# A change to a kernel

A Trainium2 kernel in Tile. Each change is traced through the code before it is run; then its result is given, and at the end why.

## The inputs

From the reference program:

~~~python
D_MODEL = 1024
BATCH = 1
SEQ = 256
DEPTH = 2
N_MIXERS = 2
N_LAYERS_A = (DEPTH + 1) // 2
N_LAYERS_B = DEPTH // 2
A_HEADS = 16
A_HEAD_DIM = D_MODEL // A_HEADS
A_GROUPS = ((128, 1), (512, 4), (2048, 16))
A_N_GROUPS = len(A_GROUPS)
A_PAD = A_GROUPS[-1][0]
Q_BLOCK = 128
B_INNER = 2 * D_MODEL
B_HEADS = 4
B_HEAD_DIM = B_INNER // B_HEADS
B_CONV = 4
B_QKV_BLOCK = 4
B_CHUNK = 128
D_FF = 4 * D_MODEL
PLE_DIM = 256
EPS = 1e-6
NEG_INF = -1e30
kernel_name = 'hybrid_dilated_attn_mlstm_trunk'
_first_inputs = setup_inputs
~~~

The reference program's inputs, by name, type and shape:

~~~text
x: float32 [1, 256, 1024]
p: float32 [2, 1, 256, 256]
a_norm: float32 [1, 1024]
a_w_qkv: float32 [1, 1024, 9216]
a_q_gain: float32 [1, 3, 64]
a_k_gain: float32 [1, 3, 64]
a_w_o: float32 [1, 1024, 1024]
b_norm: float32 [1, 1024]
b_w_up: float32 [1, 1024, 4096]
b_conv_w: float32 [1, 4, 2048]
b_conv_b: float32 [1, 2048]
b_w_q: float32 [1, 512, 4, 4]
b_w_k: float32 [1, 512, 4, 4]
b_w_v: float32 [1, 512, 4, 4]
b_w_gate: float32 [1, 6144, 8]
b_b_gate: float32 [1, 8]
b_h_gain: float32 [1, 2048]
b_skip: float32 [1, 2048]
b_w_down: float32 [1, 2048, 1024]
mlp_norm: float32 [2, 1024]
mlp_w1: float32 [2, 1024, 4096]
mlp_w2: float32 [2, 4096, 1024]
ple_norm: float32 [2, 1024]
ple_w_gate: float32 [2, 1024, 1024]
ple_w_proj: float32 [2, 256, 1024]
~~~

## The kernel

This version passes the check below. Parts that the changes do not touch are left out, as marked.

~~~python
from contextlib import ExitStack
import numpy as np
import concourse.bass as bass
import concourse.bacc as bacc
import concourse.tile as tile
from concourse import mybir
from concourse.bass_utils import run_bass_kernel_spmd
F32 = mybir.dt.float32
F32R = mybir.dt.float32r
I32 = mybir.dt.int32
AF = mybir.ActivationFunctionType
ALU = mybir.AluOpType
AX = mybir.AxisListType
PSUM = bass.MemoryType.PSUM
D, S, P = 1024, 256, 128
KT = D // P
FF = 4 * D
NI = 2 * D
H, HD = 16, 64
GROUPS = ((128, 1), (512, 4), (2048, 16))
BH = 4
EPS = 1e-6
BIG = 1e30
RSQRT_MAGIC = 1597463007.0
UC = 2048
HU = 512
SC = 384
PI = np.array([16 * c + 4 * b + a for a in range(4) for b in range(4) for c in range(16)])
def _blocks(no, ks, singles=0):
    n = no - singles
    os = [(o, o + 1) for o in range(0, n, 2)] + [(o,) for o in range(n, no)]
    return [(b, list(ks)) for b in os]
def _qkv():
    out = []
    for qt in range(4):
        out += [(qt, ("qk", g)) for g in range(3)] + [(qt, ("v", 0))]
        if qt % 2 == 0:
            out.append((qt, ("v", 2)))
    return out
def _tiles(blocks):
    return [(o, k) for b, ks in blocks for k in ks for o in b]
B_PROJ = _blocks(8, range(2))
B_WOA = _blocks(8, range(6))
B_WOB = _blocks(8, range(6, 8), 2)
B_W1 = _blocks(32, range(8))
B_W2 = _blocks(8, range(32), 8)
B_GATE = _blocks(8, range(8), 2)
B_XM = _blocks(16, range(8))
B_Z = _blocks(4, range(8))
B_WD = (_blocks(8, range(8)), _blocks(8, range(8), 2))
SEQ = {}
UNITS = []
def _add(name, n):
    SEQ[name] = len(UNITS)
    UNITS.extend([name] * n)
_add("qkv", 36)
# ... lines 57 to 63 left out
CORE = (("z0", 2), ("z1", 2), ("z2", 2), ("z3", 2), ("wd0", 4), ("proj1", 1), ("wd1", 4))
# ... lines 65 to 69 left out
NU = len(UNITS)
PCOL = {}
# ... lines 72 to 76 left out
NP = _pc
RCOL = {"wkr": (0, 256), "g0": (256, 512), "g1": (768, 512), "g2": (1280, 512)}
NR = 1792
CCOL = {"tri": (0, 128), "mA": (128, 256), "m32": (384, 32)}
NC_ = 416
# ... lines 82 to 97 left out
def build(tc, a):
    nc = tc.nc
    ctx = ExitStack()
    with ctx:
        _build(ctx, tc, nc, a)
def _build(ctx, tc, nc, a):
    def pool(n, b=1, c=ctx, **k):
        if "space" not in k:
            k["reuse_waits"] = "tile"
        return c.enter_context(tc.tile_pool(name=n, bufs=b, **k))
    base = pool("base")
    rawp, hip, lop = pool("raw", 3), pool("hi", 3 * UC // HU), pool("lo", 3 * UC // HU)
    psa = pool("psa", 3, space=PSUM)
# ... lines 111 to 115 left out
    mm = nc.tensor.matmul
    raw, hi, lo = {}, {}, {}
    def dma(u):
        if u < NU:
            raw[u] = rawp.tile([P, UC], F32, name="raw")
            nc.sync.dma_start(raw[u], a["w"][u])
    def split(u, c, back=None):
        if u >= NU:
            return
        n = u, c * 512 // HU
        if c * 512 % HU == 0:
            hi[n] = hip.tile([P, HU], F32R, name="hi")
            lo[n] = lop.tile([P, HU], F32R, name="lo")
        s = slice(c * 512, c * 512 + 512)
        d = slice(c * 512 % HU, c * 512 % HU + 512)
        with tc.high_priority(offset=-(BACK if back is None else back)):
            act(hi[n][:, d], raw[u][:, s], AF.Copy)
            dve.tensor_tensor(lo[n][:, d], raw[u][:, s], hi[n][:, d], op=ALU.subtract)
    def weights(u, c, w):
        n, c = (u, c // HU), c % HU
        return hi[n][:, c:c + w], lo[n][:, c:c + w]
    CH = 512
    WARM = 9
    BACK = 100
    LQ, LS, LD = 7, 11, 4
    fill = {}
    clock = [0]
    ahead = [7]
    lead = [LQ]
    LV = 6
    LT = 3
    PX = 30
    SA = 2
    SB = 6
    DF = 3
    GT, HS, HO = (4, 6, 7), (6, 12, 18, 24), (0, 2, 5, 7)
    ST0 = 3.5
    ST1 = 1
    TQ = 4
    TA = (12, 7)
    def at(slot, f, *args):
        fill.setdefault(slot, []).append((f, args))
    def open_slot():
        u, c = divmod(clock[0], 4)
        while ahead[0] < clock[0] + lead[0]:
            ahead[0] += 1
            split(*divmod(ahead[0], 4))
        if c == 0:
            dma(u + LD)
        return u, c
    def close_slot():
        for f, args in fill.pop(clock[0], []):
            f(*args)
        clock[0] += 1
    xctx0 = ExitStack()
    x = pool("x0", c=xctx0, side="right").tile([P, KT, S], F32, name="x")
    prm = base.tile([P, NP], F32, name="prm")
    ident = base.tile([P, P], F32, name="ident")
    ones = base.tile([P, P], F32, name="ones")
    dve.memset(ones, 1.0)
    nc.sync.dma_start(prm, a["prm"])
    for u in range(2):
        raw[u] = rawp.tile([P, UC], F32, name="raw")
        for j in range(4):
            if u == 0:
                nc.sync.dma_start(x[:, 2 * j:2 * j + 2], a["x"][:, 2 * j:2 * j + 2])
            nc.sync.dma_start(raw[u][:, j * 512:(j + 1) * 512], a["w"][u, :, j * 512:(j + 1) * 512])
    nc.sync.dma_start(ident, a["eye"])
    first = base.tile([P, 1], F32, name="first")
    act(first, ones[:, 0:1], AF.Exp)
    warm = psm.tile([P, 512], F32, name="sm")
    for _ in range(WARM):
        mm(warm[:, 0:128], ones, ones, start=True, stop=True)
    def pr(n):
        o, w = PCOL[n]
        return prm[:, o:o + w]
    hA = [base.tile([P, KT, S], F32R, name=f"h{n}") for n in "hl"]
    sqp = pool("sq", 2)
    class Stats:
        def __init__(self):
            self.n = 0
        def add(self, xp):
            t = sqp.tile([P, 512], F32, name="sqa" if self.n == 0 else "sqt", bufs=1)
            act(t, xp.rearrange("p a b -> p (a b)"), AF.Square)
            if self.n == 0:
                self.acc = t
            else:
                dve.tensor_tensor(self.acc, self.acc, t, op=ALU.add)
            self.n += 1
        def total(self):
            self.s = sqp.tile([P, S], F32, name="ssum", bufs=1)
            dve.tensor_tensor(self.s, self.acc[:, 0:256], self.acc[:, 256:512], op=ALU.add)
            self.ps = psm.tile([P, 512], F32, name="sm")
            for b in range(2):
                mm(self.ps[:, 256 + b:257 + b], self.s[:, b * P:(b + 1) * P], ones[:, 0:1], start=True, stop=True)
        def ms_eps(self):
            v = sqp.tile([P, 2], F32, name="v")
            dve.tensor_scalar(v, self.ps[:, 256:258], 1.0 / D, EPS, op0=ALU.mult, op1=ALU.add)
            return v
    def rsqrt(y, v, shape):
        t = sqp.tile(shape, F32, name="rt")
        dve.tensor_scalar(y.bitcast(I32), v.bitcast(I32), -0.5, RSQRT_MAGIC, op0=ALU.mult, op1=ALU.add)
        for _ in range(3):
            dve.tensor_tensor(t, y, y, op=ALU.mult)
            dve.scalar_tensor_tensor(t, t, -0.5, v, op0=ALU.mult, op1=ALU.mult)
            dve.scalar_tensor_tensor(y, t, 1.5, y, op0=ALU.add, op1=ALU.mult)
    def spread(ps, col, out):
        dg = sqp.tile([P, 2, P], F32, name="dg", bufs=1)
        for b in range(2):
            dve.tensor_scalar(dg[:, b], ident, col[:, b:b + 1], None, op0=ALU.mult)
        for b in range(2):
            mm(ps[:, b * P:(b + 1) * P], ones, dg[:, b], start=True, stop=True)
        act(out, ps[:, 0:256], AF.Copy)
    def scaled(h, k, xk, g):
        act(h[0][:, k], xk, AF.Copy, scale=g[:, k:k + 1])
        dve.scalar_tensor_tensor(h[1][:, k], xk, g[:, k:k + 1], h[0][:, k], op0=ALU.mult, op1=ALU.subtract)
    def rstd_rows(st, power):
        rb = sqp.tile([P, S], F32, name="rb")
        def finish():
            v = st.ms_eps()
            r = sqp.tile([P, 2], F32, name="r")
            if power == 2:
                dve.reciprocal(r, v)
            else:
                rsqrt(r, v, [P, 2])
            spread(st.ps, r, rb)
        at(clock[0] + SA, st.total)
        at(clock[0] + SB, finish)
        return rb
    def stream(blocks, rhs, done, defer=0):
        i = 0
        for os, ks in blocks:
            n = len(os)
            acc = psa.tile([P, n, S], F32, name="acc")
            for k in ks:
                for q, o in enumerate(os):
                    if i % 4 == 0:
                        u, c = open_slot()
                    wh, wl = weights(u, (i % 16) * P, P)
                    h, l = rhs(k)
                    first, last = k == ks[0] and q == 0, k == ks[-1]
                    mm(acc[:, q], wh, h, start=first, stop=False, skip_group_check=n > 1)
                    mm(acc[:, q], wh, l, start=False, stop=False, skip_group_check=n > 1)
                    mm(acc[:, q], wl, h, start=False, stop=last, skip_group_check=n > 1)
                    if last and q == n - 1:
                        if defer and i < 16:
                            at(clock[0] + defer, done, os, acc)
                        else:
                            done(os, acc)
                    if i % 4 == 3:
                        close_slot()
                    i += 1
    def from_h(h):
        return lambda k: (h[0][:, k], h[1][:, k])
    actx = ExitStack()
    atp = pool("attn", c=actx)
    nd = atp.tile([P, 2, SC], F32, name="nd")
    nc.sync.dma_start(nd, a["nd"].rearrange("p (b n) -> p b n", b=2))
    dma(2)
    dma(3)
# ... lines 276 to 284 left out
    hW = [atp.tile([P, KT, P], F32R, name=f"hW{n}") for n in "hl"]
    epsx = atp.tile([P, 2], F32, name="epsx")
    rx = atp.tile([P, 4], F32, name="rx")
    kg = atp.tile([P, 3], F32, name="kg")
    kgain = atp.tile([P, 3, 8], F32, name="kgain")
# ... lines 290 to 292 left out
    def first_stats():
        st.total()
        sw = atp.tile([P, P], F32, name="sw")
        dve.tensor_copy(sw[:, 0:64], st.s[:, 192:256])
        dve.tensor_copy(sw[:, 64:128], st.s[:, 0:64])
        for n, t in ((2, st.s[:, 64:192]), (3, sw)):
            mm(st.ps[:, 256 + n:257 + n], t, ones[:, 0:1], start=True, stop=True)
        v = atp.tile([P, 4], F32, name="v4")
        dve.tensor_scalar(v, st.ps[:, 256:260], 1.0 / D, EPS, op0=ALU.mult, op1=ALU.add)
        dve.tensor_scalar(epsx, v[:, 0:2], EPS, None, op0=ALU.mult)
        rsqrt(rx, v, [P, 4])
    def wrap():
        for n in range(2):
            act(hW[n][:, :, 0:64], hA[n][:, :, 192:256], AF.Copy)
            act(hW[n][:, :, 64:128], hA[n][:, :, 0:64], AF.Copy)
    at(0, first_stats)
    at(8, wrap)
    pj = base.tile([P, KT, S], F32, name="pj")
    rep = pj.rearrange("p a b -> p (a b)")[:, 0:NR]
    mcomp = base.tile([P, 16, 4], F32, name="mcomp")
    wgX = base.tile([P, 16, 8], F32, name="wgX")
    wgM = base.tile([P, 16, 8], F32, name="wgM")
    def small_products():
        nc.sync.dma_start(rep, a["rep"])
        wq, wk, wv = (pr(n).rearrange("p (k j) -> p k j", j=4) for n in ("wq", "wk", "wv"))
        t2 = atp.tile([P, 16, 8], F32, name="t2")
        def contract(out, w, name, n, add=None):
            o, c = RCOL[name]
            r = rep[:, o:o + c].rearrange("p (k n j) -> p k n j", n=n, j=4)
            t = atp.tile([P, 16, 8, 4], F32, name="ct")[:, :, :n]
            for k in range(0, 16, 8):
                nc.gpsimd.tensor_tensor(t[:, k:k + 8], w[:, k:k + 8, None, :].to_broadcast([P, 8, n, 4]),
                                        r[:, k:k + 8], op=ALU.mult)
            for j in range(2):
                nc.gpsimd.tensor_tensor(t[:, :, :, j], t[:, :, :, j], t[:, :, :, j + 2], op=ALU.add)
            nc.gpsimd.tensor_tensor(out, t[:, :, :, 0], t[:, :, :, 1], op=ALU.add)
            if add is not None:
                nc.gpsimd.tensor_tensor(add, add, out, op=ALU.add)
        for n, c in enumerate(((mcomp, wq, "wkr", 4), (wgX, wq, "g0", 8), (t2, wk, "g1", 8, wgX), (wgM, wv, "g2", 8))):
            at(clock[0] + 4 * n + 1, contract, *c)
    at(44, small_products)
    oT = [atp.tile([P, KT, S], F32R, name=f"oT{n}") for n in "hl"]
    QT, KTt, VT = {}, {}, {}
    STAT = {}
    def qk_stats(b, acc):
        sq = atp.tile([P, 8, HD], F32, name="sqh")
        act(sq, acc.rearrange("p (h d) -> p h d", d=HD), AF.Square)
        if b == 0:
            STAT["ss"] = atp.tile([P, 2, 8], F32, name="ss", bufs=2)
        dve.tensor_reduce(STAT["ss"][:, b], sq, axis=AX.X, op=ALU.add)
    def qk_norm(accs):
        v = atp.tile([P, 2, 8], F32, name="vqk", bufs=2)
        dve.scalar_tensor_tensor(v, STAT["ss"], 1.0 / HD, epsx[:, :, None].to_broadcast([P, 2, 8]), op0=ALU.mult, op1=ALU.add)
        f = atp.tile([P, 2, 8], F32, name="fqk", bufs=2)
        rsqrt(f, v, [P, 2, 8])
        n = atp.tile([P, 2, 512], F32, name="nqk")
        for b in range(2):
            dve.tensor_tensor(n[:, b].rearrange("p (h d) -> p h d", d=HD), accs[b].rearrange("p (h d) -> p h d", d=HD),
                              f[:, b, :, None].to_broadcast([P, 8, HD]), op=ALU.mult)
        return n
    def qk_turn(qt, g, ty, n):
        ps = pst.tile([P, 2, S], F32, name="tp")
# ... lines 355 to 357 left out
        t = [atp.tile([P, 2, S], F32R if g == 0 else F32, name=f"t{ty}{g}{n}", bufs=2) for n in ("hl" if g == 0 else "h")]
# ... lines 359 to 370 left out
    def v_tile(qt, g):
        n, c = (0, 2) if g == 0 else (1, 4)
        if (qt, n) not in VT:
            VT[qt, n] = atp.tile([P, c, 256], F32, name=f"v{n}", bufs=1 + n)
        return VT[qt, n]
    def v_out(qt, g, b, acc):
        vt = v_tile(qt, g)
        if g == 0:
            act(vt[:, b], acc, AF.Copy, scale=rx[:, b:b + 1])
            return
        c = 2 * b + (g == 2)
        n = b + 2 * (g == 2)
        for r, c4 in ((slice(0, 64), c), (slice(64, 128), (c + 1) % 4)):
            act(vt[r, c4], acc[r], AF.Copy, scale=rx[r, n:n + 1])
    def qkv_block(qt, what, g):
        u0 = clock[0] // 4
        accs = []
        for i in range(8):
            open_slot()
            for j in (2 * i, 2 * i + 1):
                b, k = divmod(j, 8)
                if k == 0:
                    pl, nm = (pss, "sc") if qt == 0 and g == 0 and what == "qk" and b == 0 else (psa, "acc")
                    accs.append(pl.tile([P, 512], F32, name=nm))
                wh, wl = weights(u0 + k // 4, k % 4 * 512, 512)
                if (what, g) == ("v", 2):
                    hh, hl = (t[:, k] for t in hW) if b else (t[:, k, 64:192] for t in hA)
                else:
                    hh, hl = (t[:, k, b * P:(b + 1) * P] for t in hA)
                mm(accs[b], hh, wh, start=(k == 0), stop=False)
                mm(accs[b], hh, wl, start=False, stop=False)
                mm(accs[b], hl, wh, start=False, stop=(k == 7))
                if k == 7:
                    if what == "qk":
                        qk_stats(b, accs[b])
                    elif g == 0:
                        v_out(qt, 0, b, accs[b][:, 0:256])
                        v_out(qt, 1, b, accs[b][:, 256:512])
                    else:
                        v_out(qt, 2, b, accs[b][:, 0:256])
# ... lines 411 to 416 left out
    INST = {}
    def scores(qt, i):
# ... lines 419 to 421 left out
        two = [(slice(r * HD, r * HD + HD), pss.tile([P, 512], F32, name="sc")[:, 0:SC]) for r in range(2)]
        for q, k, first, last in ((qh, kh, True, False), (qh, kl, False, False), (ql, kh, False, True)):
# ... lines 424 to 432 left out
        for r in range(2):
            j, ps = 2 * pair + r, two[r][1]
            sc = atp.tile([P, SC], F32, name="scs", bufs=2)
            m = atp.tile([P, 4], F32, name="m", bufs=8)
# ... lines 437 to 441 left out
    def turn(qt, i):
        pe, m = INST[qt, i]
        dve.reciprocal(m[:, 3:4], m[:, 2:3])
        dve.tensor_scalar(pe, pe, m[:, 3:4], None, op0=ALU.mult)
        ps = pst.tile([P, 2, S], F32, name="tp")
        psf = ps.rearrange("p a b -> p (a b)")[:, 0:SC]
        for k in range(3):
            nc.tensor.transpose(psf[:, k * P:(k + 1) * P], pe[:, k * P:(k + 1) * P], ident)
        pt = atp.tile([P, SC], F32, name="pt", bufs=4)
        act(pt, psf, AF.Copy)
        INST[qt, i] = pt
    OS = {}
    def values(qt, i):
        pair, b = divmod(i, 2)
        if i == 0:
            OS[qt] = psm.tile([P, 2, S], F32, name="sm")
# ... lines 458 to 461 left out
        for n in range(2):
            for out, cols, pt in two:
                mm(out, VT[qt, 0][:, n, cols], pt[:, n * P:(n + 1) * P], start=(n == 0), stop=False, skip_group_check=True)
        for e in range(2):
            c = slice(64 * e, 64 * e + 64)
            for out, cols, pt in two:
                mm(out[:, c], VT[qt, 1][:, 2 * b + e, cols], pt[:, 256 + 64 * e:320 + 64 * e], start=False, stop=True,
                   skip_group_check=True)
    def heads_done(qt):
        k = slice(2 * qt, 2 * qt + 2)
        act(oT[0][:, k], OS[qt], AF.Copy)
        dve.tensor_tensor(oT[1][:, k], OS[qt], oT[0][:, k], op=ALU.subtract)
    def attend(qt, t0, step):
        for i in range(4):
            at(t0 + int((2 * i + 1) * step) + LV, values, qt, i)
        for i in range(4):
            for r in range(2):
                at(t0 + int((2 * i + r) * step) + LT, turn, qt, 4 * (i // 2) + 2 * r + i % 2)
        for i in range(4):
            at(t0 + int(2 * i * step), scores, qt, i)
        at(t0 + int(7 * step) + LV + 1, heads_done, qt)
    for qt, (what, g) in _qkv():
        if (what, g) == ("v", 0):
            attend(qt, clock[0] + TA[qt % 2], ST0 if qt < 3 else ST1)
        qkv_block(qt, what, g)
    lead[0] = LS
    def proj(layer, p, tags):
        ptile = p.tile([P, 2, S], F32, name="pT", tag=tags[0])
        nc.sync.dma_start(ptile, a["p"][layer])
        ph = [p.tile([P, 2, S], F32R, name=f"pT{n}", tag=tags[n]) for n in (1, 2)]
        def prep():
            act(ph[0], ptile, AF.Copy)
            dve.tensor_tensor(ph[1], ptile, ph[0], op=ALU.subtract)
        return prep, ph
    prep, ph = proj(0, atp, ("n0", "n1", "sqh"))
    prep()
    def span(os):
        return slice(os[0], os[-1] + 1)
    def proj_done(os, acc):
        act(pj[:, span(os)], acc, AF.Copy)
    stream(B_PROJ, from_h(ph), proj_done)
    def add_x(os, acc):
        with tc.high_priority(offset=PX):
            dve.tensor_tensor(x[:, span(os)], x[:, span(os)], acc, op=ALU.add)
    stream(B_WOA, from_h(oT), add_x)
    def next_h(os, h, g, stats, xx):
        for k in os:
            scaled(h, k, xx[:, k], pr(g))
        if os[-1] % 2:
            stats.add(xx[:, os[-1] - 1:os[-1] + 1])
    mst = Stats()
    def wob_done(os, acc):
        add_x(os, acc)
        next_h(os, hA, "gM0", mst, x)
    stream(B_WOB, from_h(oT), wob_done)
    actx.close()
    def mlp(layer, xx, h1, mst, hid, tmp, h2, g2, gst):
        def mid(os, acc):
            u = tmp.tile([P, 2, S], F32, name="u", bufs=2)
            act(u, acc, AF.Relu)
            s = tmp.tile([P, 2, S], F32, name="s", bufs=2)
            dve.tensor_tensor(s, u, u, op=ALU.mult)
            act(hid[0][:, span(os)], u, AF.Square)
            dve.tensor_tensor(hid[1][:, span(os)], s, hid[0][:, span(os)], op=ALU.subtract)
        r2 = rstd_rows(mst, 2)
        stream(B_W1, from_h(h1), mid)
        def fin(os, acc):
            t = tmp.tile([P, 2, S], F32, name="u", bufs=2)[:, 0]
            o = os[0]
            dve.tensor_tensor(t, acc[:, 0], r2, op=ALU.mult)
            dve.tensor_tensor(xx[:, o], xx[:, o], t, op=ALU.add)
            next_h(os, h2, g2, gst, xx)
        stream(B_W2, from_h(hid), fin)
    def gate(layer, h2, gst, tmp, finish):
        rb = rstd_rows(gst, 1)
        def done(os, acc):
            n = len(os)
            t = tmp.tile([P, 2, S], F32, name="u", bufs=2)[:, 0:n]
            dve.tensor_tensor(t, acc, rb[:, None, :].to_broadcast([P, n, S]), op=ALU.mult)
            g = tmp.tile([P, 2, S], F32, name="s", bufs=2)[:, 0:n]
            act(g, t, AF.Sigmoid)
            dve.tensor_tensor(t, g, pj[:, span(os)], op=ALU.mult)
            finish(os, t)
        stream(B_GATE, from_h(h2), done, DF)
    mctx = ExitStack()
    mp = pool("mlp0", c=mctx)
    hid = [mp.tile([P, 32, S], F32R, name=f"hid{n}") for n in "hl"]
    hgp = pool("hG", c=xctx0, side="right")
    hG = [hgp.tile([P, KT, S], F32R, name=f"hG{n}") for n in "hl"]
    gst = Stats()
    mlp(0, x, hA, mst, hid, mp, hG, "gP0", gst)
    mctx.close()
    xp1 = pool("x1")
    xn = xp1.tile([P, KT, S], F32, name="xn")
    hB = [xp1.tile([P, KT, S], F32R, name=f"hB{n}") for n in "hl"]
    mctx = ExitStack()
    mp = pool("gate0", c=mctx)
    ust = Stats()
    def finish0(os, t):
        for k, o in enumerate(os):
            dve.tensor_tensor(xn[:, o].rearrange("p (c b a) -> p a b c", c=16, b=4, a=4),
                              x[:, o].rearrange("p (a b c) -> p a b c", a=4, b=4, c=16),
                              t[:, k].rearrange("p (a b c) -> p a b c", a=4, b=4, c=16), op=ALU.add)
        next_h(os, hA, "gB", ust, xn)
    gate(0, hG, gst, mp, finish0)
    mctx.close()
    xctx0.close()
    x = xn
    lctx = ExitStack()
    lp = pool("lstm", c=lctx)
    cst = lp.tile([P, NC_], F32, name="cst")
    nc.sync.dma_start(cst, a["cst"])
    def cs(n):
        o, w = CCOL[n]
        return cst[:, o:o + w]
    xc = lp.tile([P, 16, S], F32, name="xc")
    V = lp.tile([P, 2, 16, 136], F32, name="V")
    SM = [lp.tile([P, 400], F32, name=f"S{h}") for h in range(4)]
    xctx = ExitStack()
    xp_ = pool("lstm_x", c=xctx)
# ... lines 582 to 584 left out
    urb = [rstd_rows(ust, 1)]
    U = {}
    def block_diag(k):
        bm = xp_.tile([P, P], F32, name="bm", bufs=4)
        bv = xp_.tile([P, 136], F32, name="bv", bufs=4)
        for t, w in ((bm, mcomp), (bv, wvc)):
            nc.gpsimd.tensor_tensor(t[:, 0:128].rearrange("p (n j) -> p n j", j=4),
                                    m32[:, :, None].to_broadcast([P, 32, 4]),
                                    w[:, k, None, :].to_broadcast([P, 32, 4]), op=ALU.mult)
        nc.gpsimd.tensor_copy(bv[:, 128:136], wgM[:, k])
        return bm, bv
    def v_proj(k, xm, bv):
        ps = pst.tile([P, 2, S], F32, name="tp")
        for b in range(2):
            mm(ps[:, b, 0:136], xm[:, k % 2, b * P:(b + 1) * P], bv, start=True, stop=True)
        act(V[:, :, k], ps[:, :, 0:136], AF.Copy)
    def u_proj(j, bms):
        h, kk = divmod(2 * j, 4)
        if kk == 0:
            U[h] = xp_.tile([P, 4, 264], F32, name="ut", bufs=2)
            nc.gpsimd.tensor_copy(U[h][:, :, 256:264], wgX[:, 4 * h:4 * h + 4])
        ps = pst.tile([P, 2, S], F32, name="tp")
        for i in range(2):
            mm(ps[:, i], bms[i], xc[:, 2 * j + i], start=True, stop=True)
        act(U[h][:, kk:kk + 2, 0:256], ps, AF.Copy)
    gacc = lp.tile([P, 2, 8], F32, name="gacc")
    def s_mat(h):
        ps = pss.tile([P, 512], F32, name="sc")
        for k in range(4):
            mm(ps[:, 0:264], xc[:, 4 * h + k, 0:128], U[h][:, k, :], start=(k == 0), stop=(k == 3))
        for k in range(4):
            mm(ps[:, 264:400], xc[:, 4 * h + k, 128:256], U[h][:, k, 128:264], start=(k == 0), stop=(k == 3))
        act(SM[h], ps[:, 0:400], AF.Copy)
        with tc.high_priority(offset=-200):
            for k in range(4 * h, 4 * h + 4):
                act(xc[:, k], xc[:, k], AF.Copy, scale=pr("sk")[:, k:k + 1])
        for b, c in ((0, 256), (1, 392)):
            dve.tensor_tensor(gacc[:, b], SM[h][:, c:c + 8], pr("bg") if h == 0 else gacc[:, b], op=ALU.add)
    def xm_done(os, acc):
        o = os[0]
        j = o // 2
        xm = xp_.tile([P, 2, S], F32, name="xm", bufs=3)
        dve.tensor_tensor(xm, acc, urb[0][:, None, :].to_broadcast([P, 2, S]), op=ALU.mult)
        y = xp_.tile([P, 2, S], F32, name="y", bufs=2)
        for i in range(2):
            act(y[:, i], xm[:, i], AF.Identity, scale=cw[:, o + i, 3:4], bias=pr("cb")[:, o + i:o + i + 1])
        for s in range(1, 4):
            for i in range(2):
                dve.scalar_tensor_tensor(y[:, i, s:], xm[:, i, :S - s], cw[:, o + i, 3 - s:4 - s], y[:, i, s:],
                                         op0=ALU.mult, op1=ALU.add)
        act(xc[:, o:o + 2], y, AF.Silu)
        bds = [block_diag(o + i) for i in range(2)]
        t = clock[0]
        at(t + 2, v_proj, o, xm, bds[0][1])
        at(t + 2, v_proj, o + 1, xm, bds[1][1])
        at(t + 4, u_proj, j, [b[0] for b in bds])
        if j % 2:
            at(t + 6, s_mat, j // 2)
    stream(B_XM, from_h(hA), xm_done, DF)
    gates = lp.tile([P, 2, 8], F32, name="gates")
    ai = lp.tile([P, 2, 4], F32, name="ai")
    em = lp.tile([P, 2, 4], F32, name="em")
    Mrow = lp.tile([4, S], F32, name="Mrow")
    gt = lambda n: lp.tile([P, 2, 4], F32, name=n)
    SMALL = {}
    def gates_a():
        vg = lp.tile([P, 2, 8], F32, name="vg")
# ... lines 652 to 657 left out
        act(e, af, AF.Exp, scale=-1.0)
# ... lines 659 to 670 left out
    def gates_b():
        lf = SMALL["lf"]
        ps = psm.tile([P, 512], F32, name="sm")
        mm(ps[:, 0:4], cs("tri"), lf[:, 0], start=True, stop=True)
        mm(ps[:, 4:8], ones, lf[:, 0], start=True, stop=False)
        mm(ps[:, 4:8], cs("tri"), lf[:, 1], start=False, stop=True)
        bs = gt("bs")
        dve.tensor_copy(bs.rearrange("p b h -> p (b h)"), ps[:, 0:8])
        dve.tensor_tensor(ai, gates[:, :, 0:4], bs, op=ALU.subtract)
        SMALL["bs"], SMALL["ps"] = bs, ps
    def gates_c():
        ps = SMALL["ps"]
        for b in range(2):
            nc.tensor.transpose(ps[0:4, 16 + b * P:16 + (b + 1) * P], ai[:, b], ident)
        arow = lp.tile([4, S], F32, name="arow")
        dve.tensor_copy(arow, ps[0:4, 16:16 + S])
        dve.tensor_tensor_scan(Mrow, arow, arow, -3e38, ALU.max, ALU.max)
    def gates_d():
        ps = SMALL["ps"]
        for b in range(2):
            nc.tensor.transpose(ps[:, 300 + 4 * b:304 + 4 * b], Mrow[:, b * P:(b + 1) * P], ident[0:4, 0:4])
        mt = gt("mt")
        dve.tensor_tensor(mt.rearrange("p b h -> p (b h)"), ps[:, 300:308],
                          SMALL["bs"].rearrange("p b h -> p (b h)"), op=ALU.add)
        act(em, mt, AF.Exp, scale=-1.0)
    at(clock[0] + 6, gates_a)
    SZ, HEAD = {}, {}
    zp = None
    def decay(h):
        ps = pst.tile([P, 2, S], F32, name="tp")
        mm(ps[:, 0], ident[0:4, h:h + 1].to_broadcast([4, P]), Mrow, start=True, stop=True)
        w = zp.tile([P, 384], F32, name="w", bufs=2)
# ... lines 703 to 707 left out
        p = zp.tile([P, 384], F32, name="p", bufs=2)
# ... lines 709 to 712 left out
    def memory(h):
        p = HEAD[h]["p"]
        sm = psm.tile([P, 512], F32, name="sm")
        mm(sm[:, 256:257], p[:, 0:128], ones[:, 0:1], start=True, stop=True)
        mm(sm[:, 257:258], p[:, 128:256], ones[:, 0:1], start=True, stop=False)
        mm(sm[:, 257:258], p[:, 256:384], ones[:, 0:1], start=False, stop=True)
        nums = []
        ss = None
        for j in range(2):
            ps = pss.tile([P, 512], F32, name="sc")
            for i in range(2):
                k = 4 * h + 2 * j + i
                mm(ps[:, i * S:(i + 1) * S], V[:, 0, k, 0:128], p[:, 0:256], start=True, stop=False)
                mm(ps[:, i * S + 128:(i + 1) * S], V[:, 1, k, 0:128], p[:, 256:384], start=False, stop=True)
            nums.append(ps)
            t = zp.tile([P, 512], F32, name=f"nsq{j}")
            act(t, ps, AF.Square)
            if j == 0:
                ss = t
            else:
                dve.tensor_tensor(ss, ss, t, op=ALU.add)
        s1 = zp.tile([P, S], F32, name="s1")
        dve.tensor_tensor(s1, ss[:, 0:256], ss[:, 256:512], op=ALU.add)
        HEAD[h].update(sm=sm, nums=nums, s1=s1)
    def factor(h):
# ... lines 738 to 740 left out
        dd, v, f = (zp.tile([P, 2], F32, name=n) for n in ("dd", "vv", "ff"))
        dve.scalar_tensor_tensor(dd, sm[:, 256:258], -1.0, em[:, :, h], op0=ALU.mult, op1=ALU.max)
        dve.tensor_tensor(dd, sm[:, 256:258], dd, op=ALU.max)
        dve.scalar_tensor_tensor(dd, dd, EPS, dd, op0=ALU.mult, op1=ALU.mult)
        dve.scalar_tensor_tensor(v, sm[:, 258:260], BH / NI, dd, op0=ALU.mult, op1=ALU.add)
        rsqrt(f, v, [P, 2])
        fb = zp.tile([P, S], F32, name="fb")
        spread(sm, f, fb)
        HEAD[h]["fb"] = fb
    def merge(h):
        fb, nums = HEAD[h]["fb"], HEAD[h]["nums"]
        o = [t[:, h % 2 * 4:h % 2 * 4 + 4] for t in (hA if h > 1 else hB)]
        for j in range(2):
            t = zp.tile([P, 2, S], F32, name="mt", bufs=2)
            for i in range(2):
                k = 4 * h + 2 * j + i
                act(t[:, i], nums[j][:, i * S:(i + 1) * S], AF.Copy, scale=pr("hg")[:, k:k + 1])
            dve.tensor_tensor(t, t, fb[:, None, :].to_broadcast([P, 2, S]), op=ALU.mult)
            dve.tensor_tensor(t, t, xc[:, 4 * h + 2 * j:4 * h + 2 * j + 2], op=ALU.add)
            dve.tensor_tensor(t, t, SZ[h][:, 2 * j:2 * j + 2], op=ALU.mult)
            act(o[0][:, 2 * j:2 * j + 2], t, AF.Copy)
            dve.tensor_tensor(o[1][:, 2 * j:2 * j + 2], t, o[0][:, 2 * j:2 * j + 2], op=ALU.subtract)
    def z_units(h, pool_):
        sz = SZ[h] = pool_.tile([P, 4, S], F32, name="sz", bufs=2 if h else 1)
        def done(os, acc):
            t = pool_.tile([P, 2, S], F32, name="zt", bufs=1)
            dve.tensor_tensor(t, acc, urb[0][:, None, :].to_broadcast([P, 2, S]), op=ALU.mult)
            act(sz[:, span(os)], t, AF.Silu)
        stream(B_Z, from_h(hA), done)
    mst = Stats()
    def down(n):
        def done(os, acc):
            add_x(os, acc)
            if n == 1:
                next_h(os, hB, "gM1", mst, x)
        stream(B_WD[n], from_h(hA if n else hB), done)
    def close_x():
        nonlocal zp
        xctx.close()
        zp = pool("lstm_z", c=lctx)
    for part, _ in CORE:
        if part == "z0":
# ... lines 783 to 788 left out
            for n, f in zip(GT, (gates_b, gates_c, gates_d)):
                at(t + n, f)
            for h in range(4):
                for n, f in zip(HO, (decay, memory, factor, merge)):
                    at(t + HS[h] + n, f, h)
        elif part[0] == "z":
            z_units(int(part[1]), zp)
        elif part == "proj1":
            prep, ph = proj(1, zp, ("nsq0", "nsq1", "zt"))
            prep()
            stream(B_PROJ, from_h(ph), proj_done)
        else:
            down(int(part[2]))
    lctx.close()
    mctx = ExitStack()
    mp = pool("mlp1", c=mctx)
    hid = [mp.tile([P, 32, S], F32R, name=f"hid{n}") for n in "hl"]
    gst = Stats()
    mlp(1, x, hB, mst, hid, mp, hA, "gP1", gst)
    def finish1(os, t):
        dve.tensor_tensor(t, x[:, span(os)], t, op=ALU.add)
        nc.sync.dma_start(a["out"][:, span(os)], t)
    gate(1, hA, gst, mp, finish1)
    mctx.close()
    assert not fill, fill
def _pack(w, tiles):
    t = [w[k * P:(k + 1) * P, o * P:(o + 1) * P] for o, k in tiles]
    t = np.stack(t, 1).reshape(P, -1, UC)
    return [t[:, i] for i in range(t.shape[1])]
def _feat(v):
    return np.ascontiguousarray(v.reshape(-1, P).T)
def _layout(i):
    qkv = i["a_w_qkv"][0].reshape(KT, P, 3, 3, 4, 256)
    units = []
    for qt, (what, g) in _qkv():
# ... lines 824 to 859 left out
    def blk(v):
        return v[0].reshape(16, P, 4).transpose(1, 0, 2).reshape(P, 64)
# ... lines 862 to 864 left out
    par = {
# ... lines 866 to 868 left out
        "qg": np.tile(i["a_q_gain"][0].T, (2, 1)), "kg": np.tile(i["a_k_gain"][0].T, (2, 1)),
        "isl": 2.0 ** ((2 * np.arange(8)[None] + np.arange(P)[:, None] // HD + 1) * 8.0 / H),
        "bg": np.tile(i["b_b_gate"][0][None], (P, 1)),
# ... lines 872 to 882 left out
def kernel(**inputs):
    arrays = _layout({k: np.asarray(v) for k, v in inputs.items()})
    nc = bacc.Bacc("TRN2", target_bir_lowering=False, num_devices=1)
    aps = {k: nc.dram_tensor(k, v.shape, F32, kind="ExternalInput").ap() for k, v in arrays.items()}
    aps["out"] = nc.dram_tensor("out", (P, KT, S), F32, kind="ExternalOutput").ap()
    with tile.TileContext(nc) as tc:
        build(tc, aps)
    r = run_bass_kernel_spmd(nc, [arrays], core_ids=[0])
    o = np.asarray(r.results[0]["out"])
    return np.ascontiguousarray(o.transpose(2, 1, 0).reshape(1, S, D))
~~~

## The check

Each version is built for the chip and then run in the instruction-level simulator with its race detector on. The run must end, and the outputs must be finite and agree with the reference within bounds. A version can fail by a data race, a semaphore race, a deadlock, NaN or inf, wrong values, a read of memory that it has not written, or a refusal by the build. The simulator fills memory that was never written with NaN and refuses most reads of bytes that still belong to an earlier tile. Tile gives a tile its slot at its first write; tiles of one tag take their slots in the order in which the code first writes them, while other ready work may be reordered; a deadlock over slots is found when the kernel is built.

## Change 1, to the kernel above

~~~diff
--- before.py
+++ after.py
@@ -26,10 +26,11 @@
 HU = 512
 SC = 384
 PI = np.array([16 * c + 4 * b + a for a in range(4) for b in range(4) for c in range(16)])
-def _blocks(no, ks, singles=0):
-    n = no - singles
-    os = [(o, o + 1) for o in range(0, n, 2)] + [(o,) for o in range(n, no)]
+def _blocks(no, ks, first=2):
+    os = [tuple(range(first))] + [(o,) for o in range(first, no)]
     return [(b, list(ks)) for b in os]
+def _pairs(no, ks):
+    return [((o, o + 1), list(ks)) for o in range(0, no, 2)]
 def _qkv():
     out = []
     for qt in range(4):
@@ -39,15 +40,15 @@
     return out
 def _tiles(blocks):
     return [(o, k) for b, ks in blocks for k in ks for o in b]
-B_PROJ = _blocks(8, range(2))
+B_PROJ = _pairs(8, range(2))
 B_WOA = _blocks(8, range(6))
-B_WOB = _blocks(8, range(6, 8), 2)
+B_WOB = _blocks(8, range(6, 8))
 B_W1 = _blocks(32, range(8))
-B_W2 = _blocks(8, range(32), 8)
-B_GATE = _blocks(8, range(8), 2)
+B_W2 = _blocks(8, range(32), 1)
+B_GATE = _blocks(8, range(8))
 B_XM = _blocks(16, range(8))
-B_Z = _blocks(4, range(8))
-B_WD = (_blocks(8, range(8)), _blocks(8, range(8), 2))
+B_Z = _blocks(4, range(8), 1)
+B_WD = (_blocks(8, range(8)), _blocks(8, range(8)))
 SEQ = {}
 UNITS = []
 def _add(name, n):
@@ -131,6 +132,9 @@
         with tc.high_priority(offset=-(BACK if back is None else back)):
             act(hi[n][:, d], raw[u][:, s], AF.Copy)
             dve.tensor_tensor(lo[n][:, d], raw[u][:, s], hi[n][:, d], op=ALU.subtract)
+    def parts(p, name, *shape, **k):
+        t = p.tile([P, 2, *shape], F32R, name=name, **k)
+        return [t, t[:, 0], t[:, 1]]
     def weights(u, c, w):
         n, c = (u, c // HU), c % HU
         return hi[n][:, c:c + w], lo[n][:, c:c + w]
@@ -189,7 +193,7 @@
     def pr(n):
         o, w = PCOL[n]
         return prm[:, o:o + w]
-    hA = [base.tile([P, KT, S], F32R, name=f"h{n}") for n in "hl"]
+    hA = parts(base, "h", KT, S)
     sqp = pool("sq", 2)
     class Stats:
         def __init__(self):
@@ -227,8 +231,8 @@
             mm(ps[:, b * P:(b + 1) * P], ones, dg[:, b], start=True, stop=True)
         act(out, ps[:, 0:256], AF.Copy)
     def scaled(h, k, xk, g):
-        act(h[0][:, k], xk, AF.Copy, scale=g[:, k:k + 1])
-        dve.scalar_tensor_tensor(h[1][:, k], xk, g[:, k:k + 1], h[0][:, k], op0=ALU.mult, op1=ALU.subtract)
+        act(h[1][:, k], xk, AF.Copy, scale=g[:, k:k + 1])
+        dve.scalar_tensor_tensor(h[2][:, k], xk, g[:, k:k + 1], h[1][:, k], op0=ALU.mult, op1=ALU.subtract)
     def rstd_rows(st, power):
         rb = sqp.tile([P, S], F32, name="rb")
         def finish():
@@ -242,31 +246,47 @@
         at(clock[0] + SA, st.total)
         at(clock[0] + SB, finish)
         return rb
-    def stream(blocks, rhs, done, defer=0):
+    def stream(blocks, h, done, defer=0):
         i = 0
         for os, ks in blocks:
-            n = len(os)
-            acc = psa.tile([P, n, S], F32, name="acc")
+            accs = [psa.tile([P, 2, S], F32, name="acc") for _ in os]
             for k in ks:
                 for q, o in enumerate(os):
                     if i % 4 == 0:
                         u, c = open_slot()
                     wh, wl = weights(u, (i % 16) * P, P)
-                    h, l = rhs(k)
-                    first, last = k == ks[0] and q == 0, k == ks[-1]
-                    mm(acc[:, q], wh, h, start=first, stop=False, skip_group_check=n > 1)
-                    mm(acc[:, q], wh, l, start=False, stop=False, skip_group_check=n > 1)
-                    mm(acc[:, q], wl, h, start=False, stop=last, skip_group_check=n > 1)
-                    if last and q == n - 1:
+                    acc, first, last = accs[q], k == ks[0], k == ks[-1]
+                    mm(acc.rearrange("p a b -> p (a b)"), wh, h[0][:, :, k], start=first, stop=False, skip_group_check=True)
+                    mm(acc[:, 0], wl, h[1][:, k], start=False, stop=last, skip_group_check=True)
+                    if last:
                         if defer and i < 16:
-                            at(clock[0] + defer, done, os, acc)
+                            at(clock[0] + defer, done, o, acc)
                         else:
-                            done(os, acc)
+                            done(o, acc)
                     if i % 4 == 3:
                         close_slot()
                     i += 1
-    def from_h(h):
-        return lambda k: (h[0][:, k], h[1][:, k])
+    def stream_pairs(blocks, h, done):
+        i = 0
+        for os, ks in blocks:
+            acc = psa.tile([P, 2, S], F32, name="acc")
+            for k in ks:
+                for q, o in enumerate(os):
+                    if i % 4 == 0:
+                        u, c = open_slot()
+                    wh, wl = weights(u, (i % 16) * P, P)
+                    first, last = k == ks[0] and q == 0, k == ks[-1]
+                    mm(acc[:, q], wh, h[1][:, k], start=first, stop=False, skip_group_check=True)
+                    mm(acc[:, q], wh, h[2][:, k], start=False, stop=False, skip_group_check=True)
+                    mm(acc[:, q], wl, h[1][:, k], start=False, stop=last, skip_group_check=True)
+                    if last and q == 1:
+                        done(os, acc)
+                    if i % 4 == 3:
+                        close_slot()
+                    i += 1
+    def whole(out, acc):
+        act(out, acc[:, 1], AF.Copy)
+        dve.tensor_tensor(out, out, acc[:, 0], op=ALU.add)
     actx = ExitStack()
     atp = pool("attn", c=actx)
     nd = atp.tile([P, 2, SC], F32, name="nd")
@@ -303,8 +323,8 @@
         rsqrt(rx, v, [P, 4])
     def wrap():
         for n in range(2):
-            act(hW[n][:, :, 0:64], hA[n][:, :, 192:256], AF.Copy)
-            act(hW[n][:, :, 64:128], hA[n][:, :, 0:64], AF.Copy)
+            act(hW[n][:, :, 0:64], hA[n + 1][:, :, 192:256], AF.Copy)
+            act(hW[n][:, :, 64:128], hA[n + 1][:, :, 0:64], AF.Copy)
     at(0, first_stats)
     at(8, wrap)
     pj = base.tile([P, KT, S], F32, name="pj")
@@ -331,7 +351,7 @@
         for n, c in enumerate(((mcomp, wq, "wkr", 4), (wgX, wq, "g0", 8), (t2, wk, "g1", 8, wgX), (wgM, wv, "g2", 8))):
             at(clock[0] + 4 * n + 1, contract, *c)
     at(44, small_products)
-    oT = [atp.tile([P, KT, S], F32R, name=f"oT{n}") for n in "hl"]
+    oT = parts(atp, "oT", KT, S)
     QT, KTt, VT = {}, {}, {}
     STAT = {}
     def qk_stats(b, acc):
@@ -394,9 +414,9 @@
                     accs.append(pl.tile([P, 512], F32, name=nm))
                 wh, wl = weights(u0 + k // 4, k % 4 * 512, 512)
                 if (what, g) == ("v", 2):
-                    hh, hl = (t[:, k] for t in hW) if b else (t[:, k, 64:192] for t in hA)
+                    hh, hl = (t[:, k] for t in hW) if b else (t[:, k, 64:192] for t in hA[1:])
                 else:
-                    hh, hl = (t[:, k, b * P:(b + 1) * P] for t in hA)
+                    hh, hl = (t[:, k, b * P:(b + 1) * P] for t in hA[1:])
                 mm(accs[b], hh, wh, start=(k == 0), stop=False)
                 mm(accs[b], hh, wl, start=False, stop=False)
                 mm(accs[b], hl, wh, start=False, stop=(k == 7))
@@ -469,8 +489,8 @@
                    skip_group_check=True)
     def heads_done(qt):
         k = slice(2 * qt, 2 * qt + 2)
-        act(oT[0][:, k], OS[qt], AF.Copy)
-        dve.tensor_tensor(oT[1][:, k], OS[qt], oT[0][:, k], op=ALU.subtract)
+        act(oT[1][:, k], OS[qt], AF.Copy)
+        dve.tensor_tensor(oT[2][:, k], OS[qt], oT[1][:, k], op=ALU.subtract)
     def attend(qt, t0, step):
         for i in range(4):
             at(t0 + int((2 * i + 1) * step) + LV, values, qt, i)
@@ -488,81 +508,84 @@
     def proj(layer, p, tags):
         ptile = p.tile([P, 2, S], F32, name="pT", tag=tags[0])
         nc.sync.dma_start(ptile, a["p"][layer])
-        ph = [p.tile([P, 2, S], F32R, name=f"pT{n}", tag=tags[n]) for n in (1, 2)]
+        ph = parts(p, "pTp", 2, S, tag=tags[1])
         def prep():
-            act(ph[0], ptile, AF.Copy)
-            dve.tensor_tensor(ph[1], ptile, ph[0], op=ALU.subtract)
+            act(ph[1], ptile, AF.Copy)
+            dve.tensor_tensor(ph[2], ptile, ph[1], op=ALU.subtract)
         return prep, ph
-    prep, ph = proj(0, atp, ("n0", "n1", "sqh"))
+    prep, ph = proj(0, atp, ("sqh", "nqk"))
     prep()
     def span(os):
         return slice(os[0], os[-1] + 1)
     def proj_done(os, acc):
         act(pj[:, span(os)], acc, AF.Copy)
-    stream(B_PROJ, from_h(ph), proj_done)
-    def add_x(os, acc):
+    stream_pairs(B_PROJ, ph, proj_done)
+    def add_x(o, acc):
         with tc.high_priority(offset=PX):
-            dve.tensor_tensor(x[:, span(os)], x[:, span(os)], acc, op=ALU.add)
-    stream(B_WOA, from_h(oT), add_x)
-    def next_h(os, h, g, stats, xx):
-        for k in os:
-            scaled(h, k, xx[:, k], pr(g))
-        if os[-1] % 2:
-            stats.add(xx[:, os[-1] - 1:os[-1] + 1])
+            for n in range(2):
+                dve.tensor_tensor(x[:, o], x[:, o], acc[:, n], op=ALU.add)
+    stream(B_WOA, oT, add_x)
+    def next_h(k, h, g, stats, xx):
+        scaled(h, k, xx[:, k], pr(g))
+        if k % 2:
+            stats.add(xx[:, k - 1:k + 1])
     mst = Stats()
-    def wob_done(os, acc):
-        add_x(os, acc)
-        next_h(os, hA, "gM0", mst, x)
-    stream(B_WOB, from_h(oT), wob_done)
+    def wob_done(o, acc):
+        add_x(o, acc)
+        next_h(o, hA, "gM0", mst, x)
+    stream(B_WOB, oT, wob_done)
     actx.close()
     def mlp(layer, xx, h1, mst, hid, tmp, h2, g2, gst):
-        def mid(os, acc):
-            u = tmp.tile([P, 2, S], F32, name="u", bufs=2)
-            act(u, acc, AF.Relu)
-            s = tmp.tile([P, 2, S], F32, name="s", bufs=2)
-            dve.tensor_tensor(s, u, u, op=ALU.mult)
-            act(hid[0][:, span(os)], u, AF.Square)
-            dve.tensor_tensor(hid[1][:, span(os)], s, hid[0][:, span(os)], op=ALU.subtract)
+        half = {}
+        def mid(o, acc):
+            if o % 2 == 0:
+                half["u"] = tmp.tile([P, 2, S], F32, name="u", bufs=2)
+            u = half["u"]
+            whole(u[:, o % 2], acc)
+            if o % 2:
+                s = tmp.tile([P, 2, S], F32, name="s", bufs=2)
+                dve.scalar_tensor_tensor(s, u, 0.0, u, op0=ALU.max, op1=ALU.mult)
+                act(hid[1][:, o - 1:o + 1], s, AF.Copy)
+                dve.tensor_tensor(hid[2][:, o - 1:o + 1], s, hid[1][:, o - 1:o + 1], op=ALU.subtract)
         r2 = rstd_rows(mst, 2)
-        stream(B_W1, from_h(h1), mid)
-        def fin(os, acc):
+        stream(B_W1, h1, mid)
+        def fin(o, acc):
             t = tmp.tile([P, 2, S], F32, name="u", bufs=2)[:, 0]
-            o = os[0]
-            dve.tensor_tensor(t, acc[:, 0], r2, op=ALU.mult)
+            whole(t, acc)
+            dve.tensor_tensor(t, t, r2, op=ALU.mult)
             dve.tensor_tensor(xx[:, o], xx[:, o], t, op=ALU.add)
-            next_h(os, h2, g2, gst, xx)
-        stream(B_W2, from_h(hid), fin)
+            next_h(o, h2, g2, gst, xx)
+        stream(B_W2, hid, fin)
     def gate(layer, h2, gst, tmp, finish):
         rb = rstd_rows(gst, 1)
-        def done(os, acc):
-            n = len(os)
-            t = tmp.tile([P, 2, S], F32, name="u", bufs=2)[:, 0:n]
-            dve.tensor_tensor(t, acc, rb[:, None, :].to_broadcast([P, n, S]), op=ALU.mult)
-            g = tmp.tile([P, 2, S], F32, name="s", bufs=2)[:, 0:n]
+        def done(o, acc):
+            t = tmp.tile([P, 2, S], F32, name="u", bufs=2)[:, 0]
+            whole(t, acc)
+            dve.tensor_tensor(t, t, rb, op=ALU.mult)
+            g = tmp.tile([P, 2, S], F32, name="s", bufs=2)[:, 0]
             act(g, t, AF.Sigmoid)
-            dve.tensor_tensor(t, g, pj[:, span(os)], op=ALU.mult)
-            finish(os, t)
-        stream(B_GATE, from_h(h2), done, DF)
+            dve.tensor_tensor(t, g, pj[:, o], op=ALU.mult)
+            finish(o, t)
+        stream(B_GATE, h2, done, DF)
     mctx = ExitStack()
     mp = pool("mlp0", c=mctx)
-    hid = [mp.tile([P, 32, S], F32R, name=f"hid{n}") for n in "hl"]
+    hid = parts(mp, "hid", 32, S)
     hgp = pool("hG", c=xctx0, side="right")
-    hG = [hgp.tile([P, KT, S], F32R, name=f"hG{n}") for n in "hl"]
+    hG = parts(hgp, "hG", KT, S)
     gst = Stats()
     mlp(0, x, hA, mst, hid, mp, hG, "gP0", gst)
     mctx.close()
     xp1 = pool("x1")
     xn = xp1.tile([P, KT, S], F32, name="xn")
-    hB = [xp1.tile([P, KT, S], F32R, name=f"hB{n}") for n in "hl"]
+    hB = parts(xp1, "hB", KT, S)
     mctx = ExitStack()
     mp = pool("gate0", c=mctx)
     ust = Stats()
-    def finish0(os, t):
-        for k, o in enumerate(os):
-            dve.tensor_tensor(xn[:, o].rearrange("p (c b a) -> p a b c", c=16, b=4, a=4),
-                              x[:, o].rearrange("p (a b c) -> p a b c", a=4, b=4, c=16),
-                              t[:, k].rearrange("p (a b c) -> p a b c", a=4, b=4, c=16), op=ALU.add)
-        next_h(os, hA, "gB", ust, xn)
+    def finish0(o, t):
+        dve.tensor_tensor(xn[:, o].rearrange("p (c b a) -> p a b c", c=16, b=4, a=4),
+                          x[:, o].rearrange("p (a b c) -> p a b c", a=4, b=4, c=16),
+                          t.rearrange("p (a b c) -> p a b c", a=4, b=4, c=16), op=ALU.add)
+        next_h(o, hA, "gB", ust, xn)
     gate(0, hG, gst, mp, finish0)
     mctx.close()
     xctx0.close()
@@ -620,11 +643,17 @@
                 act(xc[:, k], xc[:, k], AF.Copy, scale=pr("sk")[:, k:k + 1])
         for b, c in ((0, 256), (1, 392)):
             dve.tensor_tensor(gacc[:, b], SM[h][:, c:c + 8], pr("bg") if h == 0 else gacc[:, b], op=ALU.add)
-    def xm_done(os, acc):
-        o = os[0]
+    XM = {}
+    def xm_done(o, acc):
         j = o // 2
-        xm = xp_.tile([P, 2, S], F32, name="xm", bufs=3)
-        dve.tensor_tensor(xm, acc, urb[0][:, None, :].to_broadcast([P, 2, S]), op=ALU.mult)
+        if o % 2 == 0:
+            XM[j] = xp_.tile([P, 2, S], F32, name="xm", bufs=3)
+        xm = XM[j]
+        whole(xm[:, o % 2], acc)
+        if o % 2 == 0:
+            return
+        o -= 1
+        dve.tensor_tensor(xm, xm, urb[0][:, None, :].to_broadcast([P, 2, S]), op=ALU.mult)
         y = xp_.tile([P, 2, S], F32, name="y", bufs=2)
         for i in range(2):
             act(y[:, i], xm[:, i], AF.Identity, scale=cw[:, o + i, 3:4], bias=pr("cb")[:, o + i:o + i + 1])
@@ -640,7 +669,7 @@
         at(t + 4, u_proj, j, [b[0] for b in bds])
         if j % 2:
             at(t + 6, s_mat, j // 2)
-    stream(B_XM, from_h(hA), xm_done, DF)
+    stream(B_XM, hA, xm_done, DF)
     gates = lp.tile([P, 2, 8], F32, name="gates")
     ai = lp.tile([P, 2, 4], F32, name="ai")
     em = lp.tile([P, 2, 4], F32, name="em")
@@ -717,6 +746,7 @@
         mm(sm[:, 257:258], p[:, 128:256], ones[:, 0:1], start=True, stop=False)
         mm(sm[:, 257:258], p[:, 256:384], ones[:, 0:1], start=False, stop=True)
         nums = []
+        sq = zp.tile([P, 2, 512], F32, name="nsq")
         ss = None
         for j in range(2):
             ps = pss.tile([P, 512], F32, name="sc")
@@ -725,7 +755,7 @@
                 mm(ps[:, i * S:(i + 1) * S], V[:, 0, k, 0:128], p[:, 0:256], start=True, stop=False)
                 mm(ps[:, i * S + 128:(i + 1) * S], V[:, 1, k, 0:128], p[:, 256:384], start=False, stop=True)
             nums.append(ps)
-            t = zp.tile([P, 512], F32, name=f"nsq{j}")
+            t = sq[:, j]
             act(t, ps, AF.Square)
             if j == 0:
                 ss = t
@@ -749,7 +779,7 @@
         HEAD[h]["fb"] = fb
     def merge(h):
         fb, nums = HEAD[h]["fb"], HEAD[h]["nums"]
-        o = [t[:, h % 2 * 4:h % 2 * 4 + 4] for t in (hA if h > 1 else hB)]
+        o = [t[:, h % 2 * 4:h % 2 * 4 + 4] for t in (hA if h > 1 else hB)[1:]]
         for j in range(2):
             t = zp.tile([P, 2, S], F32, name="mt", bufs=2)
             for i in range(2):
@@ -762,18 +792,22 @@
             dve.tensor_tensor(o[1][:, 2 * j:2 * j + 2], t, o[0][:, 2 * j:2 * j + 2], op=ALU.subtract)
     def z_units(h, pool_):
         sz = SZ[h] = pool_.tile([P, 4, S], F32, name="sz", bufs=2 if h else 1)
-        def done(os, acc):
-            t = pool_.tile([P, 2, S], F32, name="zt", bufs=1)
-            dve.tensor_tensor(t, acc, urb[0][:, None, :].to_broadcast([P, 2, S]), op=ALU.mult)
-            act(sz[:, span(os)], t, AF.Silu)
-        stream(B_Z, from_h(hA), done)
+        def done(o, acc):
+            if o % 2 == 0:
+                SZ["t"] = pool_.tile([P, 2, S], F32, name="zt", bufs=1)
+            t = SZ["t"]
+            whole(t[:, o % 2], acc)
+            if o % 2:
+                dve.tensor_tensor(t, t, urb[0][:, None, :].to_broadcast([P, 2, S]), op=ALU.mult)
+                act(sz[:, o - 1:o + 1], t, AF.Silu)
+        stream(B_Z, hA, done)
     mst = Stats()
     def down(n):
-        def done(os, acc):
-            add_x(os, acc)
+        def done(o, acc):
+            add_x(o, acc)
             if n == 1:
-                next_h(os, hB, "gM1", mst, x)
-        stream(B_WD[n], from_h(hA if n else hB), done)
+                next_h(o, hB, "gM1", mst, x)
+        stream(B_WD[n], hA if n else hB, done)
     def close_x():
         nonlocal zp
         xctx.close()
@@ -794,20 +828,20 @@
         elif part[0] == "z":
             z_units(int(part[1]), zp)
         elif part == "proj1":
-            prep, ph = proj(1, zp, ("nsq0", "nsq1", "zt"))
+            prep, ph = proj(1, zp, ("zt", "nsq"))
             prep()
-            stream(B_PROJ, from_h(ph), proj_done)
+            stream_pairs(B_PROJ, ph, proj_done)
         else:
             down(int(part[2]))
     lctx.close()
     mctx = ExitStack()
     mp = pool("mlp1", c=mctx)
-    hid = [mp.tile([P, 32, S], F32R, name=f"hid{n}") for n in "hl"]
+    hid = parts(mp, "hid", 32, S)
     gst = Stats()
     mlp(1, x, hB, mst, hid, mp, hA, "gP1", gst)
-    def finish1(os, t):
-        dve.tensor_tensor(t, x[:, span(os)], t, op=ALU.add)
-        nc.sync.dma_start(a["out"][:, span(os)], t)
+    def finish1(o, t):
+        dve.tensor_tensor(t, x[:, o], t, op=ALU.add)
+        nc.sync.dma_start(a["out"][:, o], t)
     gate(1, hA, gst, mp, finish1)
     mctx.close()
     assert not fill, fill
~~~

### Trace

**1. The diff, hunk by hunk.**
- `_blocks` now gives one leading block of `first` outputs (2 by default), then singles; `_pairs` is new.
- B_PROJ uses pairs. B_WOA, B_WOB, B_W1, B_GATE, B_XM and B_WD use a leading pair, then singles. B_W2 and B_Z use singles.
- `parts` makes one F32R tile [P,2,...] and returns [whole, high, low]. hA, oT, ph, hid, hG and hB use it, and their indices move to 1 and 2.
- `stream` takes one PSUM tile [P,2,S] per output, one 512-column matmul and one 256-column matmul per step. `done` gets an int `o`. `stream_pairs` keeps the old body.
- `whole` adds the two PSUM halves into SBUF.
- `proj` uses tags sqh/nqk and zt/nsq. `memory` takes one `nsq` tile.
- `add_x`, `next_h`, `mid`, `fin`, gate `done`, `finish0`, `xm_done`, the z `done`, `down` and `finish1` work per output.

**2. Is the new accumulation right?**
An acc tile is 2 x 256 fp32 = 2048 bytes, one bank. At k = ks[0] the matmul with `start=first` writes all 512 columns: acc[:,0] = wh·hi, acc[:,1] = wh·lo. The next one, `mm(acc[:, 0], wl, h[1][:, k], start=False...`, adds to columns whose bits were just set. A middle k adds to both halves; at the last k, `stop=last` marks the first half only. The Trainium skill's PSUM page says that setting last_mm has no observable effect, and the group check is skipped. The sum of the halves is wh·hi + wl·hi + wh·lo, the old three products. The two outputs of a leading pair have separate tiles, so neither start clears the other. Arithmetic closes.

**3. Are the operands legal?**
`h[0][:, :, k]` has 2 x 256 = 512 moving columns with unit inner step, which is the limit. In `whole`, `dve.tensor_tensor(out, out, acc[:, 0])` has one PSUM input. In `add_x` also one. Squaring by `(u max 0) * u` equals relu squared and is in SBUF. These close.

**4. Spaces and tags.**
hid stays 2 x 32 x 256 words. `pTp` is 2 x 2 x 256 = 1024 words, and nqk is 2 x 512 = 1024; nsq is the same. ptile of 512 words fits sqh (512) and zt (512). No growth here. The three `psa` slots hold the leading pair, with a third for the next single. For deferred pairs, the third slot serves o=2, and step 6 looks at what that means.

**5. Renamed halves.**
`scaled` writes h[1], h[2]; `wrap` reads hA[n+1]; qkv reads hA[1:]; `merge` writes [1:]; `heads_done` writes oT[1], oT[2], read by `stream` through oT[0] and oT[1]. The views share one tile, so every half read has a writer under the same tile. `mid` writes hid[1] and hid[2] for o-1 and o at each odd o, from 1 to 31. Lines 276-284 and 290-292 are left out and are not judged.

**6. Does the shorter second block disturb the deferral in `gate`?**
The first block is deferred so that `finish` of `rstd_rows` comes first. Take c0 as the clock on entry. `at(clock[0] + SA, st.total)` sets slot c0+2 and `at(clock[0] + SB, finish)` with SB = 6 sets slot c0+6. `rb` is only written inside `finish`, by `spread(st.ps, r, rb)`, whose `act(out, ps[:, 0:256], AF.Copy)` is the first write of the tile.
Old order: block 0 used i = 0..15 and was deferred to c0+3+3 = c0+6, after `finish` in the same list. Block 1 was also a pair, i = 16..31, and its `done` ran at i = 31, slot c0+7. So rb was written first.
New order with `B_GATE = _blocks(8, range(8))`: block (0,1) uses i = 0..15. o=0 ends at i = 14 and o=1 at i = 15, both in slot c0+3; both are put at c0+6, behind `finish`. Block (2,) uses i = 16..23. Slots: 16..19 is c0+4, 20..23 is c0+5. At i = 23, `last` holds, and `if defer and i < 16` is false, so `done(2, acc)` runs at once, in slot c0+5, before `close_slot` of c0+5. The close of c0+6 comes at i = 27.
So `done(2)` issues `dve.tensor_tensor(t, t, rb, op=ALU.mult)` in the code before any write of this rb exists. Tile tracks dependencies from accesses already recorded, so this read has no producer; the later write would be ordered behind it, not ahead of it. The tile has no slot before its first write. The read is of a tile never written.

**7. Could something else run `finish` earlier?**
Within `gate` and its `stream`, only `close_slot` pops `fill`, with the key clock[0], one slot at a time. SA, SB and DF are not in the diff. Nothing between `rb = rstd_rows(gst, 1)` and `stream(B_GATE...)` moves the clock. No line closes the suspicion, and it holds for gate 0 and gate 1 alike.

**8. The same question at B_XM.**
`urb` is written at slot c0+6 too. o=2 ends at i = 23 in slot c0+5, but `xm_done(2)` only does `whole` into XM[1] and returns. o=3 ends at i = 31, slot c0+7, after the write. XM[1] is written before XM[0], but each has its own key and three slots. It closes here, which gate's `done` does not imitate.

**9. The remaining users.**
In `mlp`, r2 is read by `fin` after 64 slots of B_W1. The z parts read urb much later. In `finish0`, o=2 and o=3 in either order leave `stats.add` at odd k: o=3 runs at c0+7, after o=2 at c0+5. These close. In `proj`, `pj` is complete before gate reads it.

**10. Weighing.**
The accumulation, the tags and the renamed halves hold on the printed lines. The fault is gate 0's multiplication for o=2 by an rb that has no earlier writer. It is in the order of the code, so it is there on every schedule. The forecast is that it shows as a read of unwritten memory, whether the builder or the simulator stops on it. NaN further on is a less likely first sign.

Verdict before the run: it reads memory that it has not written, or goes out of bounds (chance of passing: 4 in 100).

### Result

The version read memory that it had not written, or went out of bounds.

~~~text
RuntimeError: Attempt to read data for sbuf tensor rb_5404 (id: 999) accessed memory that's uninitialized
~~~

## Trying a fix

Step 6 already found this. The message's `rb_5404` is a tile from `rstd_rows`; `done(2)` reads it at c0+5, whereas SB = 6 puts its first write at c0+6. The single third output, from `_blocks`, exposes it. `finish` must be issued by the close of c0+4.

~~~diff
--- before.py
+++ after.py
@@ -151,5 +151,5 @@
     PX = 30
     SA = 2
-    SB = 6
+    SB = 4
     DF = 3
     GT, HS, HO = (4, 6, 7), (6, 12, 18, 24), (0, 2, 5, 7)
~~~

`st.total` stays at c0+2, `finish` moves to c0+4, and `done(2)` follows at c0+5, in both gates. B_XM and `mlp` only get their rows earlier. Outputs 0 and 1 keep two `psa` slots until c0+6, but output 2 frees the third at c0+5, so output 3 can start. No tile grows. What remains is the risk of a fault further on that this error hid. Chance of passing: 83 in 100.

The patched version passed the check.

The run confirms that the new order passes the check; the patched version was not run on a chip. The patch cures the fault and keeps the whole change. It gives up two of the four slots between `st.total` and `finish`, at every call of `rstd_rows`. "must be issued by the close of c0+4" is too strong: deferring `done(2)` past `finish` would also put the write first. No other printed place needs mending.

## Why change 1 failed

The deciding rule comes from the stated check: a read of SBUF bytes with no earlier writer, such as this one by `dve.tensor_tensor`, is refused. It is a matter of the order in which the code issues the write and the read, since a later write cannot be made the producer of an earlier read.

The passing kernel had the same threshold, `i < 16`, but its second block was a pair ending at i = 31, in c0+7, after `finish`. On a chip (not run) the code's order would multiply output 2 by whatever those bytes held, so harm follows.

The trace in hindsight. Step 6 decided it, and its slot counts hold. Step 4 announces that "step 6 looks at what that means" for the `psa` slots, and step 6 does not take it up. The pass of the patched version supports the accumulation in step 2 and the tags in step 4, in the simulator. It does not test the B_XM order of step 8 as written, since `urb` is now written at c0+4. Step 5 left lines 276-284 and 290-292 unjudged.

To carry over. When blocks of a stream are shortened while a deferral is tied to a fixed tile count such as `i < 16`, recount the slot in which each later block finishes against the slot that writes what its callback reads.
